# A change to a kernel

A Trainium2 kernel in Tile. Each change is traced through the code before it is run; then its result is given, and at the end why.

## The inputs

From the reference program:

~~~python
D_MODEL = 1024
BATCH = 1
SEQ = 256
DEPTH = 1
PLE_DIM = 256
N_DIFF_HEADS = 8
DIFF_HEAD_DIM = 64
DIFF_V_DIM = 2 * DIFF_HEAD_DIM
N_RET_HEADS = 4
RET_KEY_DIM = 128
RET_VAL_DIM = 2 * RET_KEY_DIM
D_FF = 4 * D_MODEL
Q_BLOCK = 128
RET_CHUNK = 128
EPS = 1e-6
DIFF_QK_W = N_DIFF_HEADS * 2 * DIFF_HEAD_DIM
DIFF_V_W = N_DIFF_HEADS * DIFF_V_DIM
RET_QK_W = N_RET_HEADS * RET_KEY_DIM
RET_V_W = N_RET_HEADS * RET_VAL_DIM
IN_SPLITS = (DIFF_QK_W, DIFF_QK_W, DIFF_V_W,
             RET_QK_W, RET_QK_W, RET_V_W, RET_V_W,
             D_MODEL, D_MODEL)
D_IN = sum(IN_SPLITS)
D_MIX = D_MODEL
MLA_HEADS = 8
MLA_NOPE = 64
MLA_ROPE = 32
MLA_V = 64
MLA_Q_RANK = 384
MLA_KV_RANK = 256
ROPE_BASE = 10000.0
MOBA_HEADS = 8
MOBA_HEAD_DIM = 64
MOBA_BLOCK = 256
MOBA_TOPK = 3
D_FF_2 = 2816
FFN_RES = 0.5
NEG_INF = -1e30
IN_SPLITS_2 = (MLA_Q_RANK, MLA_KV_RANK, MLA_ROPE,
             MOBA_HEADS * MOBA_HEAD_DIM, MOBA_HEADS * MOBA_HEAD_DIM, MOBA_HEADS * MOBA_HEAD_DIM)
def setup_inputs(seed=0):
    out = dict(first_inputs(seed))
    for name, value in second_inputs(seed + 1).items():
        if name != "x":
            out[name + "_2"] = value
    return out
def setup_inputs(seed=0):
    import zlib
    import numpy as np
    out = dict(_drawn_inputs(seed))
    spreads = {}
    factors = {'g_mix': 2.747,
     'lam_k1': 4.012,
     'lam_q2': 4.191,
     'g_diff_sub': 6.138,
     'g_ret_sub': 8.0,
     'g_mlp': 3.106,
     'g_ple': 200.0,
     'ffn1_norm_2': 6.52,
     'mix_norm_2': 6.453,
     'mla_q_norm_2': 8.0,
     'mla_kv_norm_2': 8.0,
     'ffn2_norm_2': 7.572,
     'final_norm_2': 20.45}
    for name, (base, spread) in spreads.items():
        noise = np.random.default_rng([zlib.crc32(name.encode()), seed]).standard_normal(out[name].shape)
        drawn = base * np.exp(spread * noise) if base else spread * noise
        out[name] = __import__('jax').numpy.asarray(drawn.astype(out[name].dtype))
    for name, factor in factors.items():
        out[name] = (out[name] * factor).astype(out[name].dtype)
    return out
~~~

## The kernel

This version passes the check below. Parts that the changes do not touch are left out, as marked.

~~~python
import math
from collections import deque
from contextlib import ExitStack
import numpy as np
import concourse.bacc as bacc
import concourse.bass as bass
import concourse.tile as tile
from concourse import mybir
from concourse.bass_utils import run_bass_kernel_spmd
F32 = mybir.dt.float32
F32R = mybir.dt.float32r
I32 = mybir.dt.int32
AF = mybir.ActivationFunctionType
OP = mybir.AluOpType
AX = mybir.AxisListType
S = 256
D = 1024
EPS = 1e-6
BIG = 1e32
LAM_INIT = 0.8 - 0.6 * math.exp(0.0)
SLOPES = [2.0 ** -(h + 1) for h in range(8)]
MLA_SCALE = 96.0 ** -0.5
RET_SCALE = 128.0 ** -0.5
N_RAW = 3
N_HL = 5
N_R = 12
L_PLE = 2
L_MIX = 3
L_FFN = 3
Y1 = 0
Y2 = 2
Y3 = 2
N_WARM = 6
N_L = 4
N_P = 2
N_F = 10
class Pair:
    def __init__(self, hi, lo):
        self.hi, self.lo = hi, lo
class Banks:
    def __init__(self, ps, name):
        self.tiles = [ps.tile([128, 512], F32, name=f"{name}_{b}") for b in range(2)]
    def __getitem__(self, key):
        return self.tiles[key[1]][(key[0],) + key[2:]]
class Net:
    def __init__(self, nc, tc, ctx, I, out):
        self.nc, self.tc, self.I, self.out = nc, tc, I, out
        self.sb = ctx.enter_context(tc.tile_pool(name="sb", bufs=1))
        self.tmp = ctx.enter_context(tc.tile_pool(name="tmp", bufs=2))
        self.ps = ctx.enter_context(tc.tile_pool(name="ps", bufs=1, space=bass.MemoryType.PSUM))
        ctx.enter_context(tc.manual_schedule())
        self.raw = [self.sb.tile([128, 2048], F32, name=f"raw{i}") for i in range(N_RAW)]
        self.wh = [self.sb.tile([128, 1024], F32R, name=f"wh{i}") for i in range(N_HL)]
        self.wl = [self.sb.tile([128, 1024], F32R, name=f"wl{i}") for i in range(N_HL)]
        self.rfree = deque(self.sb.tile([128, 1024], F32R, name=f"r{i}") for i in range(N_R))
        self.ffree = deque(self.sb.tile([128, 1024], F32, name=f"f{i}") for i in range(N_F))
        self.G = [Banks(self.ps, f"g{i}") for i in range(2)]
        self.B01 = Banks(self.ps, "b01")
        self.B2 = self.ps.tile([128, 512], F32, name="b2")
        self.B3 = self.ps.tile([128, 512], F32, name="b3")
        self.ng = 0
        self.nsmall = 0
        self.pieces = []
        self.units = []
        self.queue = deque()
        self.active = []
        self.wait = 0
        self.held = set()
        self.Lfree = deque(self.sb.tile([128, 2, 384], F32, name=f"L{i}") for i in range(N_L))
        self.pfree = deque(self.sb.tile([128, 2, 384], F32, name=f"pT{i}") for i in range(N_P))
    def R(self):
        self.minr = min(getattr(self, "minr", 99), len(self.rfree) - 1)
        return self.rfree.popleft()
    def Fs(self):
        self.minf = min(getattr(self, "minf", 99), len(self.ffree) - 1)
        return self.ffree.popleft()
    def freeR(self, *ts):
        self.rfree.extend(ts)
    def freeF(self, *ts):
        self.ffree.extend(ts)
    def small(self, n, dt=F32):
        self.nsmall += 1
        return self.sb.tile([128, n], dt, name=f"sm{self.nsmall}")
    def few(self, n, dt=F32):
        return self.tmp.tile([128, 8], dt, name="few", tag="few", bufs=96)[:, :n]
    def pair(self, n):
        hs = [self.R() for _ in range((n + 3) // 4)]
        ls = [self.R() for _ in range((n + 3) // 4)]
        p = Pair([hs[t // 4][:, t % 4 * 256:t % 4 * 256 + 256] for t in range(n)],
                 [ls[t // 4][:, t % 4 * 256:t % 4 * 256 + 256] for t in range(n)])
        p.slots = hs + ls
        p.hs, p.ls = hs, ls
        return p
    def mm(self, out, a, b, start, stop):
        self.nc.tensor.matmul(out, a, b, start=start, stop=stop, skip_group_check=True)
    def mm3(self, out, ah, al, bh, bl, start, stop):
        self.mm(out, ah, bh, start, False)
        self.mm(out, ah, bl, False, False)
        self.mm(out, al, bh, False, stop)
    def tr(self, out, a, n=128):
        self.nc.tensor.transpose(out, a, self.ident[:n, :n])
    def act(self, out, a, f=AF.Copy, **k):
        self.nc.scalar.activation(out, a, f, **k)
    def tt(self, out, a, b, op):
        self.nc.vector.tensor_tensor(out, a, b, op=op)
    def ts(self, out, a, s1, s2, op0, op1=None):
        if op1 is None:
            self.nc.vector.tensor_scalar(out, a, s1, None, op0=op0)
        else:
            self.nc.vector.tensor_scalar(out, a, s1, s2, op0=op0, op1=op1)
    def stt(self, out, a, s, b, op0, op1):
        self.nc.vector.scalar_tensor_tensor(out, a, s, b, op0=op0, op1=op1)
    def sub_hi(self, lo, z, hi):
        self.tt(lo, z, hi.bitcast(F32), OP.subtract)
# ... lines 115 to 138 left out
    def piece(self, parts, units):
        p = len(self.pieces)
        self.pieces.append(parts)
        for i, (off, size, u) in enumerate(units):
            u["piece"], u["off"], u["size"] = p, off, size
            u["last"] = i == len(units) - 1
            self.units.append(u)
    def dma_piece(self, p, part=None):
        if p >= len(self.pieces):
            return
        raw = self.raw[p % N_RAW]
        for src, off, a, pitch, c0, n in self.pieces[p]:
            dst = raw[:, off:off + a * pitch].rearrange("p (a b) -> p a b", b=pitch)[:, :, c0:c0 + n]
            k = slice(0, a) if part is None else slice(part * (a // 2), (part + 1) * (a // 2))
            self.nc.sync.dma_start(dst[:, k, :], src[:, k, :])
    def wsrc(self, j):
        u = self.units[j]
        n = u["size"]
        return (self.raw[u["piece"] % N_RAW][:, u["off"]:u["off"] + n],
                self.wh[j % N_HL][:, :n], self.wl[j % N_HL][:, :n])
    def split_hi(self, upto):
        while self.nhi <= min(upto, len(self.units) - 1):
            src, hi, _ = self.wsrc(self.nhi)
            self.act(hi, src)
            self.nhi += 1
    def split_lo(self, upto):
        while self.nlo <= min(upto, len(self.units) - 1):
            src, hi, lo = self.wsrc(self.nlo)
            self.sub_hi(lo, src, hi)
            u = self.units[self.nlo]
            if u["last"]:
                self.dma_piece(u["piece"] + N_RAW)
            self.nlo += 1
    @staticmethod
    def wap(w, r0, nk, c0, n):
        return w[r0:r0 + 128 * nk, c0:c0 + n].rearrange("(k p) n -> p k n", p=128)
    def unit(self, pe, pre=None, post=None):
        return {"pe": pe, "pre": pre, "post": post}
    def run_units(self):
        held = deque()
        for i, u in enumerate(self.units):
            self.at = i
# ... lines 181 to 189 left out
            if u["post"]:
                held.append(u["post"])
            while held and (self.xstat or not getattr(held[0], "scaled", False)):
                held.popleft()()
    def launch(self, gen, gap=1, when=None):
        self.queue.append((gen, gap, when, self.at + 2))
    def step(self):
        for g in list(self.active):
            try:
                next(g)
            except StopIteration:
                self.active.remove(g)
        self.wait -= 1
        while self.queue and self.wait <= 0:
# ... lines 204 to 208 left out
            next(gen)
            self.active.append(gen)
    def now(self, gen):
        self.active.append(gen)
    def want(self, *banks):
        while self.held & set(banks):
            yield
    def get(self, free):
        while not free:
            yield
        return free.popleft()
    def drain(self, cond):
        n = 0
        while not cond():
            self.at += 1
            self.step()
            n += 1
            assert n < 200, "tasks do not end"
        self.drained = getattr(self, "drained", 0) + n
    def ws_pe(self, outs, act, kts, first, last, n=512):
        def pe(hi, lo):
            js, ts = range(len(kts)), range(n // 128)
            for j, t in ([(j, t) for t in ts for j in js] if last else [(j, t) for j in js for t in ts]):
                c = slice(j * n + t * 128, j * n + t * 128 + 128)
                a, kt = act(), kts[j]
                self.mm3(outs()[t], hi[:, c], lo[:, c], a.hi[kt], a.lo[kt],
                         first and j == 0 and t % 2 == 0, last and j == len(kts) - 1)
        return pe
    def as_pe(self, outs, act, kts, n, first, last, blocks=(0, 1)):
        def pe(hi, lo):
            a = act()
            for j, kt in enumerate(kts):
                for b in blocks:
                    t = slice(b * 128, b * 128 + 128)
                    c = slice(j * n, j * n + n)
                    o = outs()[b]
                    self.mm(o, a.hi[kt][:, t], hi[:, c], first and j == 0, False)
                    self.mm(o, a.hi[kt][:, t], lo[:, c], False, False)
                    self.mm(o, a.lo[kt][:, t], hi[:, c], False, last and j == len(kts) - 1)
        return pe
    def gemm(self, w, act, c0, kind, post, kts=range(8), r0=0, pre=None, n=512, scaled=False, per=None, halves=False):
        kts = list(kts)
        st = {}
        def begin():
            if pre:
                pre()
            st["g"] = self.G[self.ng % 2]
            self.ng += 1
        def outs():
            g = st["g"]
            if kind == "ws":
                return [g[:, t // 2, t % 2 * 256:t % 2 * 256 + 256] for t in range(4)]
            return [g[:, b, :n] for b in range(2)]
        def end():
            post(st["g"])
        end.scaled = scaled
        if halves:
            for h in range(2):
                def outs2(h=h):
                    return [st["g"][:, h, t * 256:t * 256 + 256] for t in range(2)]
                def end2(h=h):
                    post(st["g"], h)
                end2.scaled = scaled
                us = []
                for i in range(2):
                    f = self.ws_pe(outs2, act, kts[4 * i:4 * i + 4], i == 0, i == 1, 256)
                    us.append((1024 * i, 1024, self.unit(f, begin if h == i == 0 else None, end2 if i else None)))
                self.piece([(self.wap(w, r0 + 128 * kts[0], 8, c0 + 256 * h, 256), 0, 8, 256, 0, 256)], us)
            return
        per = per or (2 if n > 256 else 4)
        units = []
        for i in range(0, len(kts), per):
            ks = kts[i:i + per]
            first, last = i == 0, i + per >= len(kts)
            f = (self.ws_pe(outs, act, ks, first, last) if kind == "ws"
                 else self.as_pe(outs, act, ks, n, first, last))
            units.append((ks, self.unit(f, begin if first else None, end if last else None)))
        for i in range(0, len(units), 2):
            two = units[i:i + 2]
            ks = [k for u in two for k in u[0]]
            us, off = [], 0
            for kk, u in two:
                us.append((off, len(kk) * n, u))
                off += len(kk) * n
            self.piece([(self.wap(w, r0 + 128 * ks[0], len(ks), c0, n), 0, len(ks), n, 0, n)], us)
    def prologue(self):
        nc, sb, I = self.nc, self.sb, self.I
        x = I["x"]
        xt = [self.Fs(), self.Fs()]
        def load_x(h):
            for b in range(2):
                c = slice(h * 512, h * 512 + 512)
                nc.sync.dma_start(xt[b][:, c], x[0, b * 128:b * 128 + 128, c])
# ... lines 302 to 305 left out
        rows0 = sb.tile([8, 128], F32, name="rows0")
        rows = sb.tile([62, 128], F32, name="rows")
        def load_gain(name, n, dst):
            nc.sync.dma_start(dst, bass.AP(tensor=I[name].tensor, offset=I[name].offset, ap=[[128, n], [1, 128]]))
# ... lines 310 to 325 left out
        self.ones = sb.tile([128, 128], F32, name="ones")
        nc.gpsimd.memset(self.ones, 1.0)
        self.ident = sb.tile([128, 128], F32, name="ident")
# ... lines 329 to 331 left out
        self.g = sb.tile([128, 70], F32, name="gains")
        self.rb = sb.tile([128, 256], F32, name="rb")
        self.rb1 = sb.tile([128, 256], F32, name="rb1")
        self.diag = sb.tile([128, 2, 128], F32, name="diag")
        self.acc = [sb.tile([128, 256], F32, name=f"acc{i}") for i in range(2)]
# ... lines 337 to 340 left out
        gm = self.gc("g_mix")
        banks = [self.B01[:, 0], self.B01[:, 1], self.B2, self.B3] + [self.G[1][:, i % 2, i // 2 * 256:] for i in range(4)]
        def warm(n):
            for _ in range(n):
                self.mm(self.G[0][:, 0, 0:128], self.ones, self.ones, True, True)
        def transposes(ts):
            for t in ts:
                for b in range(2):
                    self.tr(banks[t][:, b * 128:b * 128 + 128], xt[b][:, t * 128:t * 128 + 128])
        warm(4)
        transposes(range(2))
        nc.tensor.transpose(self.B3[:, 504:512], rows0, self.ident[:8, :8])
        self.act(self.g[:, 0:8], self.B3[:, 504:512])
        transposes(range(2, 4))
        transposes(range(4, 8))
# ... lines 356 to 364 left out
        def stats():
            yield
            for i in range(2):
                x1 = self.xT[1].rearrange("p (a b c) -> p a b c", b=2, c=256)[:, :, i, :]
                self.act(x1, self.G[1][:, i].rearrange("p (a c) -> p a c", c=256))
            junk = self.Fs()
            ss, ms = self.few(2), self.few(2)
            self.act(junk, xt[0], AF.Square, accum_out=ss[:, 0:1])
            yield
            self.act(junk, xt[1], AF.Square, accum_out=ss[:, 1:2])
            yield
            self.ts(ms, ss, 1.0 / D, EPS, OP.mult, OP.add)
            self.rsqrt(ms, 2, self.r)
            self.make_diag()
            self.freeF(junk, *xt)
            for t in range(4):
                self.act(self.xtile(t), banks[t][:, 0:256])
# ... lines 382 to 393 left out
    def gc(self, name):
        r0 = self.gcol[name][0]
        return lambda t: self.g[:, r0 + t:r0 + t + 1]
    def rest_of_prologue(self):
        nc, sb, I = self.nc, self.sb, self.I
        s1, s2 = self.Fs(), self.Fs()
        self.dm = sb.tile([128, 384], F32, name="dm")
# ... lines 401 to 409 left out
        self.pt = sb.tile([128, 2, 256], F32, name="p_tok")
# ... lines 411 to 423 left out
        self.tt(lp, lv[:, 0::2, :], lv[:, 1::2, :], OP.mult)
        nc.vector.tensor_reduce(ls, lp, axis=AX.X, op=OP.add)
        le = self.few(2)
        self.act(le, ls, AF.Exp)
# ... lines 428 to 436 left out
        self.decay = sb.tile([128, 4, 384], F32, name="decay")
# ... lines 438 to 441 left out
    def positions(self):
        nc, sb = self.nc, self.sb
        f = self.Fs()
        posr, pk, neg = f.bitcast(I32)[:, 0:256], f[:, 256:512], f[:, 512:896]
        posc, pq = self.few(2, I32), self.small(2)
        P = self.I["positions_2"]
# ... lines 448 to 451 left out
        yield
        nc.vector.tensor_copy(pq, posc)
        nc.vector.tensor_copy(pk, posr)
        self.dm2, self.mask = self.decay[:, 0, :], self.decay[:, 1, :]
        for c, k, b in ((slice(0, 128), slice(0, 128), 0), (slice(128, 384), slice(0, 256), 1)):
# ... lines 457 to 477 left out
        self.CC = sb.tile([128, 2, 32], F32, name="rope_cos")
        self.SS = sb.tile([128, 2, 32], F32, name="rope_sin")
# ... lines 480 to 487 left out
    def causal(self, t, fill):
        for c in (slice(0, 128), slice(256, 384)):
            self.nc.gpsimd.affine_select(t[:, c], t[:, c], pattern=[[-1, 128]], compare_op=OP.is_ge, fill=fill,
                                         base=0, channel_multiplier=1)
    def make_diag(self, r=None):
        r = self.r if r is None else r
        for b in range(2):
            self.ts(self.diag[:, b, :], self.ident, r[:, b:b + 1], None, OP.mult)
    def bcast(self, rb):
        self.mm(self.B3[:, 256:512], self.ones, self.diag.rearrange("p a b -> p (a b)"), True, True)
        self.act(rb, self.B3[:, 256:512])
    def mean_sq(self, a, o):
        for b in range(2):
            self.mm(o[:, b:b + 1], a[:, b * 128:b * 128 + 128], self.mean_col, True, True)
# ... lines 502 to 520 left out
    def add_up(self, a, cs):
        for i, c in enumerate(cs[1:]):
            self.nc.gpsimd.tensor_tensor(a, a if i else cs[0], c, op=OP.add)
    def chain(self, ts, weighted=False, late=2):
# ... lines 525 to 527 left out
        for _ in range(late):
            yield
        yield from self.want("B3")
        o, ms = self.B3[:, 0:4], self.few(4)
        for i in range(2 if weighted else 1):
            self.mean_sq(self.acc[i], o[:, 2 * i:2 * i + 2])
# ... lines 534 to 541 left out
        yield
        yield from self.want("B3")
        self.bcast(self.rb)
        self.xstat = True
        if weighted:
            self.make_diag(self.r1)
            yield
            yield
            yield from self.want("B3")
            self.bcast(self.rb1)
            gf = self.gc("g_final")
# ... lines 553 to 558 left out
    def xtile(self, t):
        return self.xT[t // 4][:, t % 4 * 256:t % 4 * 256 + 256]
# ... lines 561 to 574 left out
    def group_tiles(c, h=None):
        return range(4 * c, 4 * c + 4) if h is None else range(4 * c + 2 * h, 4 * c + 2 * h + 2)
    def drop_x(self):
        if self.xn.slots:
            self.freeR(*self.xn.slots)
            self.xn.slots = []
    def lo_x(self, t, g):
        self.stt(self.nx.lo[t], self.xtile(t), g(t), self.nx.hi[t].bitcast(F32), OP.mult, OP.subtract)
    def rb2(self, rb=None):
        rb = self.rb if rb is None else rb
        return rb[:, None, :].to_broadcast([128, 2, 256])
    @staticmethod
    def v2(ap):
        return ap.rearrange("p (a b) -> p a b", b=256)
    def split2(self, zs, hi, lo):
        for _ in self.split2_later(zs, hi, lo):
            pass
    def split2_later(self, zs, hi, lo):
        cs = [slice(0, 512), slice(512, 1024)]
        for z, c in zip(zs, cs):
            self.act(hi[:, c], z)
        yield
        for z, c in zip(zs, cs):
            self.sub_hi(lo[:, c], z, hi[:, c])
    def ev_rows(self, g, scale=None):
        f = self.Fs()
        for b in range(2):
            z = self.v2(f[:, b * 512:b * 512 + 512])
            if scale is None:
                self.tt(z, self.v2(g[:, b]), self.rb2(), OP.mult)
            else:
                self.stt(z, self.v2(g[:, b]), scale, self.rb2(), OP.mult, OP.mult)
        return f
    def ev_tok(self, g, f=AF.Copy):
        s = self.Fs()
        for b in range(2):
            self.act(s[:, b * 512:b * 512 + 512], g[:, b], f, scale=self.r[:, b:b + 1])
        return s
    def block1_mix(self):
        w = self.I["w_in"][0]
        X = lambda: self.xn
        self.qa, self.ka, self.va = {}, {}, {}
        def qk(dst, key, c0, scale=None):
            def post(g):
                dst[key] = self.ev_rows(g, scale)
            self.gemm(w, X, c0, "ws", post, scaled=True)
        def vv(dst, key, c0, after=None):
            def post(g):
                dst[key] = self.ev_tok(g)
                if after:
                    after()
            self.gemm(w, X, c0, "as", post, scaled=True)
# ... lines 627 to 637 left out
        def heads(i):
            def go():
                self.dY[i] = self.Fs()
                if i == 0:
                    self.ya, self.yr = self.pair(8), self.pair(8)
                for l in range(4):
                    self.launch(self.diff_head(i, l), 3)
                self.launch(self.diff_norm(i), 1, lambda: self.dn[i] == 4)
            return go
# ... lines 647 to 652 left out
        def rets():
            for c in range(2):
                self.rY[c] = self.Fs()
            for h in range(4):
                self.launch(self.ret_head(h), 2)
            self.launch(self.ret_norm(), 1, lambda: self.rn == 4 and len(self.rg) == 2)
        vv(self.ret, "v1", 4608, rets)
        def gr(c):
            def post(g):
                self.rg[c] = self.ev_tok(g, AF.Silu)
            self.gemm(w, X, 5120 + 512 * c, "as", post)
# ... lines 664 to 668 left out
        def gate(key, c0, drop=False):
            def sigmoid(f):
                self.act(f, f, AF.Sigmoid)
                yield
            def post(g):
                self.gate[key] = self.ev_rows(g)
                self.now(sigmoid(self.gate[key]))
                if drop:
                    self.drop_x()
            self.gemm(w, X, c0, "ws", post)
# ... lines 679 to 683 left out
        def post_r(c):
            def post(g):
                f = self.gate["r", c]
                for b in range(2):
                    s = slice(b * 512, b * 512 + 512)
                    self.tt(f[:, s], f[:, s], g[:, b], OP.mult)
            return post
        def post_a(c):
            def post(g):
                f, a = self.gate["r", c], self.gate["a", c]
                hi, lo = self.mix.hs[c], self.mix.ls[c]
                for b in range(2):
                    s = slice(b * 512, b * 512 + 512)
                    self.tt(a[:, s], a[:, s], g[:, b], OP.mult)
                    self.tt(a[:, s], a[:, s], f[:, s], OP.add)
                self.split2([a[:, 0:512], a[:, 512:1024]], hi, lo)
                self.freeF(f, a)
                if c == 1:
                    self.freeR(*self.ya.slots, *self.yr.slots)
            return post
        def need(cond):
            return lambda: self.drain(cond)
        for c in range(2):
            self.gemm(self.I["w_branch_ret"][0], yr, 512 * c, "ws", post_r(c), pre=need(lambda: self.rfin))
        def need_a():
            self.drain(lambda: self.dfin[0] and self.dfin[1])
            if not hasattr(self, "mix"):
                self.mix = self.pair(8)
        for c in range(2):
            self.gemm(self.I["w_branch_diff"][0], ya, 512 * c, "ws", post_a(c), pre=need_a)
        def post_o(c):
            def post(g, h=None):
                def add(t):
                    i = t % 4
                    self.tt(self.xtile(t), self.xtile(t), g[:, i // 2, i % 2 * 256:i % 2 * 256 + 256], OP.add)
                ts = self.group_tiles(c, h)
                self.new_x(ts, add, self.gc("g_mlp"))
                if ts[-1] == 7:
                    self.freeR(*self.mix.slots)
                self.now(self.chain(ts))
            return post
        for c in range(2):
            self.gemm(self.I["w_out"][0], lambda: self.mix, 512 * c, "ws", post_o(c), halves=c == 1)
    def scores(self, q, k):
        for e in range(2):
            self.mm(self.B01[:, e, 0:128], q[e][:, 0:128], k[e][:, 0:128], True, True)
        for e in range(2):
            self.mm(self.B01[:, e, 128:384], q[e][:, 128:256], k[e], True, True)
    def softmax(self, logits, L):
        logits(L)
        nm, s, rs = self.few(4), self.few(4), self.few(4)
        for b, c in ((0, slice(0, 128)), (1, slice(128, 384))):
            self.nc.vector.tensor_reduce(nm[:, 2 * b:2 * b + 2], L[:, :, c], axis=AX.X, op=OP.max, negate=True)
        yield
        for b, c in ((0, slice(0, 128)), (1, slice(128, 384))):
# ... lines 739 to 741 left out
        yield
        self.nc.vector.reciprocal(rs, s)
        return rs
    def probsT(self, ps, src, dst):
        for i in range(3):
            self.tr(ps[:, i * 128:i * 128 + 128], src[:, i * 128:i * 128 + 128])
        self.act(dst, ps[:, 0:384])
    def values(self, o, n, pT, v):
        for qb, ks in ((0, (0,)), (1, (0, 1))):
            for kb in ks:
                t = slice(qb * 128, qb * 128 + 128) if kb == 0 else slice(256, 384)
                self.mm(o[:, qb * n:qb * n + n], pT[:, t], v(kb), kb == 0, kb == qb)
    def diff_head(self, i, l):
        h = 4 * i + l
        c = slice(l * 256, l * 256 + 256)
        rows = (slice(0, 64), slice(64, 128))
        L = yield from self.get(self.Lfree)
        yield from self.want("B01")
        self.scores([self.qa[i][r, c] for r in rows], [self.ka[i][r, c] for r in rows])
        def logits(L):
            for e in range(2):
                self.stt(L[:, e], self.dm, -SLOPES[h], self.B01[:, e, 0:384], OP.mult, OP.add)
        rs = yield from self.softmax(logits, L)
        rl = self.few(2)
        self.ts(rl, rs[:, 1::2], self.lam[:, 0:1], None, OP.mult)
        for b, cc in ((0, slice(0, 128)), (1, slice(128, 384))):
            self.ts(L[:, 1, cc], L[:, 1, cc], rl[:, b:b + 1], None, OP.mult)
            self.stt(L[:, 0, cc], L[:, 0, cc], rs[:, 2 * b:2 * b + 1], L[:, 1, cc], OP.mult, OP.subtract)
        yield
        yield
        pT = yield from self.get(self.pfree)
        yield from self.want("B2")
        self.probsT(self.B2, L[:, 0], pT[:, 0])
        self.Lfree.append(L)
        yield
        yield from self.want("B3")
        o = self.B3[:, 0:256]
        self.values(o, 128, pT[:, 0], lambda kb: self.va[i][:, kb * 512 + l * 128:kb * 512 + l * 128 + 128])
        self.pfree.append(pT)
        Y = self.dY[i][:, c]
        self.act(Y, o)
        junk = self.tmp.tile([128, 256], F32, name="jk", tag="jk", bufs=2)
        for b in range(2):
            bs = slice(b * 128, b * 128 + 128)
            self.act(junk[:, bs], Y[:, bs], AF.Square, accum_out=self.dss[i][:, 2 * l + b:2 * l + b + 1])
        self.dn[i] += 1
    def split_rows(self, o, g, hi, lo):
        for a, gc, h in zip(o, g, hi):
            self.act(h, a, scale=gc)
        yield
        for a, gc, h, l in zip(o, g, hi, lo):
            self.stt(l, a, gc, h.bitcast(F32), OP.mult, OP.subtract)
    def diff_norm(self, i):
        self.freeF(self.qa[i], self.ka[i], self.va[i])
        ms = self.few(8)
        self.ts(ms, self.dss[i], 1.0 / 128, EPS, OP.mult, OP.add)
        r = self.rsqrt(ms, 8, self.dss[i])
        yield
        Y = self.dY[i]
        for l in range(4):
            for b in range(2):
                s = Y[:, l * 256 + b * 128:l * 256 + b * 128 + 128]
                self.ts(s, s, r[:, 2 * l + b:2 * l + b + 1], None, OP.mult)
        yield
        yield
        for p in range(2):
            yield from self.want("B2")
            self.held.add("B2")
            for l in (2 * p, 2 * p + 1):
                for b in range(2):
                    self.tr(self.B2[:, l % 2 * 256 + b * 128:l % 2 * 256 + b * 128 + 128],
                            Y[:, l * 256 + b * 128:l * 256 + b * 128 + 128])
            t = 4 * i + 2 * p
            yield from self.split_rows([self.B2[:, 0:256], self.B2[:, 256:512]], [self.gd[:, 0:1]] * 2,
                                       self.ya.hi[t:t + 2], self.ya.lo[t:t + 2])
            self.held.remove("B2")
            yield
        self.freeF(Y)
        self.dfin[i] = True
    def ret_head(self, h):
        c = slice(h * 256, h * 256 + 256)
        q, k = self.ret["q"][:, c], self.ret["k"][:, c]
        p = self.B2
        pT = yield from self.get(self.pfree)
        yield from self.want("B2")
        self.mm(p[:, 0:256], k[:, 0:128], q, True, True)
        self.mm(p[:, 256:384], k[:, 128:256], q[:, 128:256], True, True)
        self.stt(pT[:, 0], p[:, 0:384], RET_SCALE, self.decay[:, h, :], OP.mult, OP.mult)
        yield
        yield
        yield from self.want("B3")
        o = self.B3
        v = self.ret[f"v{h // 2}"]
        self.values(o, 256, pT[:, 0], lambda kb: v[:, kb * 512 + h % 2 * 256:kb * 512 + h % 2 * 256 + 256])
        self.pfree.append(pT)
        Y = self.rY[h // 2][:, h % 2 * 512:h % 2 * 512 + 512]
        self.act(Y, o)
        junk = self.tmp.tile([128, 256], F32, name="jk", tag="jk", bufs=2)
        for b in range(2):
            self.act(junk, Y[:, b * 256:b * 256 + 256], AF.Square, accum_out=self.rss[:, 2 * h + b:2 * h + b + 1])
        self.rn += 1
    def ret_norm(self):
        self.freeF(*self.ret.values())
        ms = self.few(8)
        self.ts(ms, self.rss, 1.0 / 256, EPS, OP.mult, OP.add)
        r = self.rsqrt(ms, 8, self.rss)
        yield
        def scale(h):
            for b in range(2):
                s = self.rY[h // 2][:, h % 2 * 512 + b * 256:h % 2 * 512 + b * 256 + 256]
                g = self.rg[h // 2][:, b * 512 + h % 2 * 256:b * 512 + h % 2 * 256 + 256]
                self.stt(s, s, r[:, 2 * h + b:2 * h + b + 1], g, OP.mult, OP.mult)
        scale(0)
        yield
        gr = self.gc("g_ret_sub")
        for h in range(4):
            if h < 3:
                scale(h + 1)
            yield from self.want("B3")
            self.held.add("B3")
            Y = self.rY[h // 2][:, h % 2 * 512:h % 2 * 512 + 512]
            o = [self.B3[:, j * 256:j * 256 + 256] for j in range(2)]
            for j in range(2):
                for b in range(2):
                    self.tr(o[j][:, b * 128:b * 128 + 128], Y[:, b * 256 + j * 128:b * 256 + j * 128 + 128])
            yield from self.split_rows(o, [gr(2 * h), gr(2 * h + 1)], self.yr.hi[2 * h:2 * h + 2],
                                       self.yr.lo[2 * h:2 * h + 2])
            self.held.remove("B3")
            yield
        self.freeF(*self.rY.values(), *self.rg.values())
        self.rfin = True
    def down_tiles(self):
        return [self.B01[:, t // 2, t % 2 * 256:t % 2 * 256 + 256] for t in range(4)] + \
               [(self.B2, self.B3)[t // 2][:, t % 2 * 256:t % 2 * 256 + 256] for t in range(4)]
    def down(self, w, i, r0, act, nk, first, last, post):
        for c in range(2):
            us = []
            if last and c == 1 and nk == 4:
                for h in range(2):
                    f = self.ws_pe(lambda h=h: self.down_tiles()[4 + 2 * h:6 + 2 * h], act, range(4), first, last, 256)
                    us.append((h * 1024, 1024, self.unit(f, None, lambda h=h: post(1, h))))
                self.piece([(self.wap(w, r0, nk, 512 + 256 * h, 256), 1024 * h, nk, 256, 0, 256) for h in range(2)], us)
                continue
            for j in range(0, nk, 2):
                f = self.ws_pe(lambda c=c: self.down_tiles()[4 * c:4 * c + 4], act, [j, j + 1],
                               first and j == 0, last and j + 2 == nk)
                p = (lambda c=c: post(c)) if j + 2 == nk else None
                us.append((j * 512, 1024, self.unit(f, None, p)))
            self.piece([(self.wap(w, r0, nk, 512 * c, 512), 0, nk, 512, 0, 512)], us)
    def split_free(self, f, hh):
        yield from self.split2_later([f[:, 0:512], f[:, 512:1024]], hh.hs[0], hh.ls[0])
        self.freeF(f)
# ... lines 894 to 896 left out
        def up(i):
            def post(g):
                hh = self.h[i] = self.pair(4)
                f = self.ev_rows(g)
                zs = [f[:, 0:512], f[:, 512:1024]]
                for z in zs:
                    self.stt(z, z, 0.0, z, OP.max, OP.mult)
                self.now(self.split_free(f, hh))
            self.gemm(w1, lambda: self.xn, 512 * i, "ws", post, scaled=True)
        def dn(i):
            def post(c, h=None):
                if c == 1 and h != 0:
                    self.freeR(*self.h[i].slots)
                if i == 7:
                    tiles = self.down_tiles()
                    ts = self.group_tiles(c, h)
                    self.new_x(ts, lambda t: self.tt(self.xtile(t), self.xtile(t), tiles[t], OP.add), self.gc("g_ple"))
                    self.now(self.chain(ts))
            self.down(w2, i, 512 * i, lambda: self.h[i], 4, i == 0, i == 7, post)
# ... lines 916 to 923 left out
    def also(f, g):
        def both():
            if f:
                f()
            g()
        return both
    def side_of_ffn(self):
        self.now(self.p_split())
        self.now(self.positions())
    def p_split(self):
        slot = self.R()
        self.pp = Pair([slot[:, 0:256], slot[:, 256:512]], [slot[:, 512:768], slot[:, 768:1024]])
        self.pp_slot = slot
        g = self.G[self.ng % 2]
        self.ng += 1
        for j in range(2):
            for b in range(2):
                self.tr(g[:, 0, j * 256 + b * 128:j * 256 + b * 128 + 128], self.pt[:, b, j * 128:j * 128 + 128])
        self.act(slot[:, 0:512], g[:, 0])
        yield
        self.sub_hi(slot[:, 512:1024], g[:, 0], slot[:, 0:512])
    def ple(self):
        self.pw = {}
        def post_p(c):
            def post(g):
                f = self.pw[c] = self.Fs()
                for b in range(2):
                    self.act(f[:, b * 512:b * 512 + 512], g[:, b])
                if c == 1:
                    self.freeR(self.pp_slot)
            return post
# ... lines 955 to 966 left out
                def add(t):
                    if t % 2 == 0:
                        b = t % 4 // 2
                        self.tt(sg[b], sg[b], f[:, b * 512:b * 512 + 512], OP.mult)
                        x = self.xT[c][:, b * 512:b * 512 + 512]
                        self.tt(x, x, sg[b], OP.add)
# ... lines 973 to 981 left out
    def swiglu(self, pre, g_next, final=False):
# ... lines 983 to 985 left out
        def silu(f, n=1024):
            self.act(f[:, 0:n], f[:, 0:n], AF.Silu)
            yield
            for c in range(0, n, 512):
                self.tt(self.v2(f[:, c:c + 512]), self.v2(f[:, c:c + 512]), self.rb2(), OP.mult)
        def gate(i):
            def post(g):
                f = sg[i] = self.ev_rows(g)
                self.now(silu(f))
            self.gemm(wg, lambda: self.xn, 512 * i, "ws", post, scaled=True)
        def up(i):
            def post(g):
                hh = self.h[i] = self.pair(4)
                f = sg[i]
                for b in range(2):
                    s = slice(b * 512, b * 512 + 512)
                    self.tt(f[:, s], f[:, s], g[:, b], OP.mult)
                self.now(self.split_free(f, hh))
            self.gemm(wu, lambda: self.xn, 512 * i, "ws", post)
        def both():
            st = {}
            def begin():
                st["g"] = self.G[self.ng % 2]
                self.ng += 1
            def outs():
                return [st["g"][:, t // 2, t % 2 * 256:t % 2 * 256 + 256] for t in range(4)]
            def post():
                self.now(later(st["g"]))
            def later(g):
                hh = self.h[5] = self.pair(2)
                f = self.Fs()
                self.tt(self.v2(f[:, 0:512]), self.v2(g[:, 0]), self.rb2(), OP.mult)
                yield
                yield from silu(f, 512)
                self.tt(f[:, 0:512], f[:, 0:512], g[:, 1], OP.mult)
                yield
                self.act(hh.hs[0][:, 0:512], f[:, 0:512])
                yield
                self.sub_hi(hh.ls[0][:, 0:512], f[:, 0:512], hh.hs[0][:, 0:512])
                self.freeF(f)
            for i in range(2):
                us = []
                for j in range(2):
                    k = 4 * i + 2 * j
                    f = self.ws_pe(outs, lambda: self.xn, [k, k + 1], k == 0, k == 6)
                    us.append((j * 1024, 1024, self.unit(f, begin if k == 0 else None, post if k == 6 else None)))
                self.piece([(self.wap(wg, 512 * i, 4, 2560, 256), 0, 4, 512, 0, 256),
                            (self.wap(wu, 512 * i, 4, 2560, 256), 0, 4, 512, 256, 256)], us)
# ... lines 1034 to 1037 left out
            def post(c):
                if c == 1:
                    self.freeR(*self.h[i].slots)
                if i == 5:
                    assert self.x1_done
                    tiles = self.down_tiles()
                    for ts in [range(4)] if c == 0 else [range(4, 6), range(6, 8)]:
                        self.new_x(ts, lambda t: self.stt(self.xtile(t), tiles[t], 0.5, self.xtile(t), OP.mult, OP.add),
                                   self.gc(g_next))
                        self.now(self.chain(ts, late=L_MIX))
# ... lines 1048 to 1057 left out
    def down_final(self, wd, i, nk):
        def outs(c):
            return lambda: [self.B01[:, c, :], (self.B2, self.B3)[c]]
        if i < 5:
            for c in range(2):
                us = []
                for j in range(0, nk, 2):
# ... lines 1065 to 1068 left out
                    p = (lambda: self.freeR(*self.h[i].slots)) if i < 4 and c == 1 and j + 2 == nk else None
                    us.append((j * 512, 1024, self.unit(f, None, p)))
                self.piece([(self.wap(wd, 512 * i, nk, 512 * c, 512), 0, nk, 512, 0, 512)], us)
            return
        self.put_off = [[], []]
        def fin():
            self.fss = self.small(4)
            for c in range(2):
                self.finish(0, c)
            for c in range(2):
                for f, hi, lo in self.put_off[c]:
                    f(hi, lo)
                self.finish(1, c)
# ... lines 1082 to 1084 left out
    def first_block(self, outs, i, kts, c):
        def pe(hi, lo):
            self.as_pe(outs, lambda: self.h[i], kts, 512, False, i == 5, (0,))(hi, lo)
            self.put_off[c].append((self.as_pe(outs, lambda: self.h[i], kts, 512, False, i == 5, (1,)), hi, lo))
        return pe
    def finish(self, b, c):
        f, ss = self.xtok[b], self.fss[:, 2 * b + c:2 * b + c + 1]
        cs = [slice(0, 512), slice(512, 1024)]
        s = cs[c]
        o = self.B01[:, c, :] if b == 0 else (self.B2, self.B3)[c]
        self.stt(f[:, s], o, 0.5, f[:, s], OP.mult, OP.add)
        self.act(self.xsq[:, s], f[:, s], AF.Square, accum_out=ss)
# ... lines 1097 to 1108 left out
        def put_out():
            self.stt(f[:, s], f[:, s], r, self.grow[:, s], OP.mult, OP.mult)
            self.nc.sync.dma_start(self.out[0, rows, s], f[:, s])
# ... lines 1112 to 1134 left out
    def block2_mix(self):
        w = self.I["w_in_2"][0]
        X = lambda: self.xn
# ... lines 1138 to 1142 left out
        def post_c(c):
            def post(g):
                for b in range(2):
                    if c == 0:
                        self.cF[b] = self.Fs()
                    self.act(self.cF[b][:, c * 336:c * 336 + 336], g[:, b, 0:336])
                if c == 1:
                    self.now(self.latents())
            return post
# ... lines 1152 to 1154 left out
        def uq(i):
            def post(g):
                f = self.mla["qF", i] = self.Fs()
                for b in range(2):
                    self.act(f[:, b * 384:b * 384 + 384], g[:, b, 0:384], scale=self.rq[:, b:b + 1])
                self.now(self.rope(f))
            self.gemm(wq, lambda: self.cq, 384 * i, "as", post, kts=range(3), n=384,
                      pre=lambda: self.drain(lambda: self.latent))
        def ukv(i):
            def post(g):
# ... lines 1165 to 1167 left out
                for b in range(2):
# ... lines 1169 to 1173 left out
                    self.act(v, kv[:, :, 64:128], scale=self.rkv[:, b:b + 1])
                    self.nc.vector.tensor_copy(fk[:, :, 64:96], self.kr[:, b, None, :].to_broadcast([128, 4, 32]))
                if i == 1:
                    self.freeR(*self.cT)
# ... lines 1178 to 1180 left out
        def moba():
            for j in range(4):
                self.launch(self.attn_pair(j, "moba"))
        def post_m(key, scale):
            def post(g):
                self.m[key] = self.ev_rows(g, scale)
                if key == "k":
                    moba()
            return post
        def post_mv(g):
            self.drop_x()
            self.m["v"] = self.ev_tok(g)
# ... lines 1193 to 1203 left out
            def begin():
                if k == 0:
                    for c in range(2):
                        st[c] = self.G[self.ng % 2]
                        self.ng += 1
                self.drain(lambda: (("mla", "moba")[k // 4], k % 4) in self.adone)
            def pe(hi, lo):
                o = self.oT[k // 4]
                for t in range(8):
                    c, p = slice(t * 128, t * 128 + 128), st[t // 4][:, t % 4 // 2, t % 2 * 256:t % 2 * 256 + 256]
                    self.mm3(p, hi[:, c], lo[:, c], o.hi[k % 4], o.lo[k % 4], k == 0 and t % 2 == 0, k == 7)
            def post():
                for c in range(2):
                    self.post_o2(c, st[c])
# ... lines 1218 to 1221 left out
    def post_o2(self, c, g):
        def add(t):
            i = t % 4
            self.tt(self.xtile(t), self.xtile(t), g[:, i // 2, i % 2 * 256:i % 2 * 256 + 256], OP.add)
        for ts in [range(4)] if c == 0 else [range(4, 6), range(6, 8)]:
            self.new_x(ts, add, self.gc("ffn2_norm_2"))
            self.now(self.chain(ts, late=L_FFN))
        if c == 1:
            self.freeR(*self.oT[0].slots, *self.oT[1].slots)
            self.now(self.x_tokens())
    def latents(self):
        ss, ms = self.few(4), self.few(4)
        junk = self.Fs()
        for b in range(2):
            self.act(junk[:, 0:384], self.cF[b][:, 0:384], AF.Square, scale=self.r[:, b:b + 1], accum_out=ss[:, b:b + 1])
            self.act(junk[:, 384:640], self.cF[b][:, 384:640], AF.Square, scale=self.r[:, b:b + 1],
                     accum_out=ss[:, 2 + b:3 + b])
        yield
# ... lines 1240 to 1244 left out
        def tiles(ts, o, bank):
            yield from self.want(bank)
            self.held.add(bank)
            for t, p in zip(ts, o):
                for b in range(2):
                    self.tr(p[:, b * 128:b * 128 + 128], self.cF[b][:, t * 128:t * 128 + 128])
            yield from self.split_rows(o, [gs[t] for t in ts], [his[t] for t in ts], [los[t] for t in ts])
            self.held.remove(bank)
        yield from tiles((0, 1), [self.B2[:, 0:256], self.B2[:, 256:512]], "B2")
        self.ts(ms[:, 0:2], ss[:, 0:2], 1.0 / 384, EPS, OP.mult, OP.add)
# ... lines 1255 to 1259 left out
        self.cq, self.ckv = Pair(his[:3], los[:3]), Pair(his[3:], los[3:])
        yield from tiles((2, 3), [self.B3[:, 0:256], self.B3[:, 256:512]], "B3")
        yield from tiles((4,), [self.B01[:, 0, 0:256]], "B01")
        self.latent = True
        yield
        kr = self.kr = self.sb.tile([128, 2, 32], F32, name="kr")
        t1, t2 = (junk[:, i:i + 64].rearrange("p (b c) -> p b c", c=32) for i in (0, 64))
        for b in range(2):
            self.ts(t1[:, b], self.cF[b][:, 640:672], self.r[:, b:b + 1], None, OP.mult)
# ... lines 1269 to 1271 left out
        self.tt(kr, t1, t2, OP.add)
        self.freeF(junk, *self.cF.values())
    def rope(self, f):
        t = self.tmp.tile([128, 4, 32], F32, name="rt", tag="rt")
        for b in range(2):
            v = f[:, b * 384:b * 384 + 384].rearrange("p (h c) -> p h c", c=96)
            x, x1, x2 = v[:, :, 64:96], v[:, :, 64:80], v[:, :, 80:96]
            C = self.CC[:, b, None, :].to_broadcast([128, 4, 32])
# ... lines 1280 to 1286 left out
    def attn_pair(self, j, kind):
        if kind == "mla":
            qf, kf = self.mla["qF", j // 2], self.mla["kF", j // 2]
            T = self.Fs()
            yield from self.want("B2", "B3")
            for e in range(2):
                p = (self.B2, self.B3)[e]
                for i, f in enumerate((qf, kf)):
                    for b in range(2):
                        c = b * 384 + (j % 2 * 2 + e) * 96
                        self.tr(p[0:96, i * 256 + b * 128:i * 256 + b * 128 + 128], f[:, c:c + 96])
                self.act(T[0:96, e * 512:e * 512 + 512], p[0:96, :])
            yield
            if j % 2:
                self.freeF(qf, kf)
            q, k = ([T[0:96, e * 512 + i:e * 512 + i + 256] for e in range(2)] for i in (0, 256))
            v, key = self.mla["v"], 0
            def logits(L):
                for e in range(2):
                    self.stt(L[:, e], self.B01[:, e, 0:384], MLA_SCALE, self.mask, OP.mult, OP.add)
        else:
            c = slice(j * 256, j * 256 + 256)
            rows = (slice(0, 64), slice(64, 128))
            q, k = ([self.m[n][r, c] for r in rows] for n in "qk")
            v, key = None, 1
            def logits(L):
                for e in range(2):
                    self.stt(L[:, e], self.dm2, -SLOPES[2 * j + e], self.B01[:, e, 0:384], OP.mult, OP.add)
        L = yield from self.get(self.Lfree)
        yield from self.want("B01")
        self.scores(q, k)
        if kind == "mla":
            self.freeF(T)
        rs = yield from self.softmax(logits, L)
        for _ in range(Y1):
            yield
        pT = yield from self.get(self.pfree)
        while v is None:
            v = self.m.get("v")
            if v is None:
                yield
        yield from self.want("B2", "B3")
        for e in range(2):
            self.probsT((self.B2, self.B3)[e], L[:, e], pT[:, e])
        self.Lfree.append(L)
        for _ in range(Y2):
            yield
        if key not in self.oT:
            self.oT[key] = self.pair(4)
        o = self.oT[key]
        yield from self.want("B2")
        p = self.B2[:, 0:256].rearrange("p (b e d) -> p b e d", e=2, d=64)
        for b, ks in ((0, (0,)), (1, (0, 1))):
            for e in range(2):
                for kb in ks:
                    t = slice(b * 128, b * 128 + 128) if kb == 0 else slice(256, 384)
                    self.mm(p[:, b, e], pT[:, e, t], v[:, kb * 512 + j * 128 + e * 64:kb * 512 + j * 128 + e * 64 + 64],
                            b == e == kb == 0, kb == b)
        self.pfree.append(pT)
        y = self.tmp.tile([128, 256], F32, name="jk", tag="jk", bufs=2)
        self.tt(y.rearrange("p (n d) -> p n d", d=64), self.B2[:, 0:256].rearrange("p (n d) -> p n d", d=64),
                rs[:, :, None].to_broadcast([128, 4, 64]), OP.mult)
        for _ in range(Y3):
            yield
        yield from self.want("B3")
        self.held.add("B3")
        z = self.B3[:, 0:256]
        for b in range(2):
            self.tr(z[:, b * 128:b * 128 + 128], y[:, b * 128:b * 128 + 128])
        self.act(o.hi[j], z)
        yield
        self.sub_hi(o.lo[j], z, o.hi[j])
        self.held.remove("B3")
        self.adone.add((kind, j))
        if kind == "mla":
            self.mla["n"] += 1
            if self.mla["n"] == 4:
                self.freeF(self.mla["v"])
        else:
            self.nmo += 1
            if self.nmo == 4:
                self.freeF(*self.m.values())
    def build(self):
        self.oT = {}
        self.block1_mix()
        self.relu_ffn()
        self.ple()
        self.swiglu("ffn1", "mix_norm_2")
        self.block2_mix()
        self.swiglu("ffn2", None, final=True)
        self.prologue()
        self.run_units()
NAMES = [
    "x", "p", "g_mix", "w_in", "lam_q1", "lam_k1", "lam_q2", "lam_k2", "g_diff_sub", "g_ret_sub", "w_branch_diff",
    "w_branch_ret", "w_out", "g_mlp", "w_ff1", "w_ff2", "g_ple", "w_ple_gate", "w_ple", "g_final", "positions_2",
    "ffn1_norm_2", "ffn1_w_gate_2", "ffn1_w_up_2", "ffn1_w_down_2", "mix_norm_2", "w_in_2", "mla_q_norm_2",
    "mla_w_uq_2", "mla_kv_norm_2", "mla_w_ukv_2", "w_out_2", "ffn2_norm_2", "ffn2_w_gate_2", "ffn2_w_up_2",
    "ffn2_w_down_2", "final_norm_2"]
def build(nc, tc, I, out):
    with ExitStack() as ctx:
        Net(nc, tc, ctx, I, out).build()
def kernel(**inputs):
    nc = bacc.Bacc("TRN2", target_bir_lowering=False, num_devices=1)
    arrays, aps = {}, {}
    for name in NAMES:
        a = np.ascontiguousarray(inputs[name])
        arrays[f"in_{name}"] = a
        aps[name] = nc.dram_tensor(f"in_{name}", a.shape, mybir.dt.from_np(a.dtype), kind="ExternalInput").ap()
    out = nc.dram_tensor("out", (1, S, D), F32, kind="ExternalOutput").ap()
    with tile.TileContext(nc) as tc:
        build(nc, tc, aps, out)
    r = run_bass_kernel_spmd(nc, [arrays], core_ids=[0])
    return r.results[0]["out"]
~~~

## The check

Each version is built for the chip and then run in the instruction-level simulator with its race detector on. The run must end, and the outputs must be finite and agree with the reference within bounds. A version can fail by a data race, a semaphore race, a deadlock, NaN or inf, wrong values, a read of memory that it has not written, or a refusal by the build. The simulator fills memory that was never written with NaN and refuses most reads of bytes that still belong to an earlier tile. Tile gives a tile its slot at its first write; tiles of one tag take their slots in the order in which the code first writes them, while other ready work may be reordered; a deadlock over slots is found when the kernel is built.

## Change 1, to the kernel above

~~~diff
--- before.py
+++ after.py
@@ -27,8 +27,8 @@
 L_PLE = 2
 L_MIX = 3
 L_FFN = 3
-Y1 = 0
-Y2 = 2
+Y1 = 2
+Y2 = 1
 Y3 = 2
 N_WARM = 6
 N_L = 4
~~~

### Trace

1. One hunk, two constants. `Y1` goes from 0 to 2: two extra yields in `attn_pair` after `softmax` and before `pfree` is taken. `Y2` goes from 2 to 1: one yield fewer between `probsT` and `values`. These touch how long `L`, `pT` and `rs` live, when `y` is written, and when B2 and B3 are used. No shape, index, operand or engine changes.

2. Where each delay sits. A mla pair takes `T` and yields once. Both kinds then take `L`, fill B01 by `scores`, and run `logits` with no yield between. `softmax` yields twice. Counting from `scores` at step 0, `probsT` fell at step 2 and now falls at 4. `values` moves from 4 to 5, and the transposes of `y` move from 6 to 7, when nothing stalls.

3. Does any PSUM content survive across the changed yields? B01 is written by `scores` and read by `logits` in one step. `probsT` writes B2 and B3, and `self.act(dst, ps[:, 0:384])` reads each within the call. `values` fills B2 and `self.tt(y...` reads it before the `Y3` yields. Only `z` in B3 lives over a yield, and `self.held.add("B3")` covers it. The moved yields therefore lie where no bank holds live data, and Tile orders the engines' accesses to the banks.

4. `L` slots: `N_L = 4`. A task takes one at 0 and returns it at 4, after `self.Lfree.append(L)`. With one start per step, tasks 1 to 4 hold slots at steps 0 to 3. At step 4 task 1, earlier in `active`, returns its slot before task 5 asks. Under a stall, `get` yields until a slot is free. The old `L`'s reads precede the next writes in program order, so the reuse is an ordinary tracked dependency.

5. `pT` slots: `N_P = 2`. The slot is taken at 4 and returned at 5, so the hold shrinks from two steps to one. Could holders starve others? A holder waits only for `m["v"]` or for unheld banks, never for another `L` or `pT`. A moba task waiting for `v` now arrives two steps later, so it tends to wait less. The gemm order is partly left out; the printed `post_mv` sets `v` without asking for `pT`. No circular wait appears.

6. The `jk` tag has two buffers, and `y` must survive `Y3 = 2` yields. Does denser use of `values` put three `y` tiles in flight? Take `probsT` at t, t+1, t+2. The `y` writes fall at t+1, t+2, t+3. Task 1 transposes at t+3, before task 3 in the list writes its `y` at t+3. A fourth task's `probsT` at t+3 finds B3 held and yields.

7. Following B3: task 1 releases it at t+4 after `sub_hi`, and task 2, next in the list, takes it. Task 3 takes it at t+5 and releases at t+6, where task 4 may go on. At most two `y` tiles are unread when a third is written. The window is the same as under `Y2 = 2`, where four tasks enter before the first hold. The slot order stays sound while tasks keep their launch order.

8. `few` has 96 buffers, and `rs` lives one step longer. Each pair allocates three tiles; eight pairs make 24, and `latents` adds six. Rotation through 96 within a task's life does not follow from the printed lines.

9. The free lists: `T` is released at `scores`, before `Y1`, so its life is not lengthened directly. `mla["v"]` and the `m` tiles return about one step later, after the last pair. The `oT` pair is taken one step later, when no fewer R slots need be free. Is a `popleft` on an empty deque possible? Ten F slots carry, among others, the two of `xT`, up to four `qF`/`kF`, `v`, some `T` and three `m`; the exact overlap depends on omitted launch lines in `ukv` and `block2_mix`. A one-step shift is a small risk there.

10. Consumption: the output unit's `begin` drains until `(kind, k % 4)` is in `adone`, set after `o.lo[j]` is written. One added step per pair stays far below the `n < 200` assertion. No unit can read `oT` early.

11. Weighing: values are unchanged, only issue positions move. The riskiest access is `y` in the two `jk` slots; it is closed by the B3 hold and list order in steps 6 and 7. Slot-list exhaustion remains a slim possibility. The forecast is a pass.

Verdict before the run: it passes the check (chance of passing: 88 in 100).

### Result

The version deadlocked.

~~~text
DeadlockException: Deadlock detected!
Tile jk_7879 (needed by I-7880, InstTensorTensor from kernel.py::105) is waiting for a slot of tag 'jk' (without tag= or offset=, a tile's tag is its name) of pool 'tmp' (bufs=2); all of that tag's slots are held by jk_7820, jk_7828.
If the tiles on a line above must be live at the same time, raise bufs= for their tag or give some of them another tag.
  line 1396, in kernel: with tile.TileContext(nc) as tc:
~~~

## Trying a fix

The multiply into `jk_7879` (`I-7880`) is the third live `y`; `jk_7820` and `jk_7828` still await their transposes, issued later. Those two numbers lie eight apart: the earlier multiply and six `values` matmuls fit, so two pairs wrote `y` in one step. Steps 6 and 7 assumed staggered entry, but `want` reserves nothing, so two waiting pairs can run `probsT` together at s. With `Y2 = 1` both write `y` and return `pT` at s+1; the next pair runs `probsT` there and writes `y` at s+2, before the first transposes at s+3. `Y2 = 1` set it off. The repair must bound unread `y` to two. `N_P = 2` does so if `pT` returns after `y` is transposed; more `jk` buffers would cost SBUF. The printed `junk` uses never cross a yield.

~~~diff
--- before.py
+++ after.py
@@ -1343,5 +1343,4 @@
                     self.mm(p[:, b, e], pT[:, e, t], v[:, kb * 512 + j * 128 + e * 64:kb * 512 + j * 128 + e * 64 + 64],
                             b == e == kb == 0, kb == b)
-        self.pfree.append(pT)
         y = self.tmp.tile([128, 256], F32, name="jk", tag="jk", bufs=2)
         self.tt(y.rearrange("p (n d) -> p n d", d=64), self.B2[:, 0:256].rearrange("p (n d) -> p n d", d=64),
@@ -1354,4 +1353,5 @@
         for b in range(2):
             self.tr(z[:, b * 128:b * 128 + 128], y[:, b * 128:b * 128 + 128])
+        self.pfree.append(pT)
         self.act(o.hi[j], z)
         yield
~~~

Every pair with an unread `y` now holds one of two `pT` slots, so a third `y` is written only after an earlier one's transposes are in program order. A holder waits only for banks whose holders end one step later, so no circle of slots forms. Space is unchanged. Later pairs keep `L`, and mla pairs waiting for `L` keep `T`, some steps longer; an empty `ffree` is the main risk, since launch lines are left out. A pass is likely. Chance of passing: 83 in 100.

The patched version passed the check.

The run confirms that returning `pT` behind the transposes clears the slot deadlock with both constants kept; it was not run on a chip. It cures the fault and gives up the early return of `pT`, so a third pair's `probsT` no longer overlaps two unread `y`. No run tried `Y2 = 1` alone, and the lines that launch the mla pairs are left out, so the share of `Y1`, and what brought two pairs to `probsT` in one step, stay open. "A holder waits only for banks" is false: `while v is None` also waits while holding `pT`. The sentence that the printed `junk` uses never cross a yield holds only for the tiles of tag `jk`; the `junk` of `stats` and of `latents` is an `Fs` slot and does cross one, without touching the `jk` slots.

## Why change 1 failed

Under `tc.manual_schedule()` each engine keeps the written order, and a tag's slot comes back only at its tile's last use, so a `y` write that finds no free slot holds up everything written after it on VectorE, and the build deadlocks if PE work written ahead of the first one's transposes waits for any of that. `want` only tests `held`, so the number of writers is set by `pT`. Before the change, a hold of two steps, as long as `Y3`, let the first pair's transposes come ahead of a third write.

On a chip. The build stops while the instructions are being ordered, so no program exists and nothing reaches a chip.

The trace in hindsight. Step 6 asked the right question, about three `y` tiles in two slots, but took `probsT` at t, t+1, t+2, one task per step. Nothing enforces that spacing: `step` runs every active generator.

Step 7 then concluded that at most two `y` tiles are unread. Its claim that the window is the same as under `Y2 = 2` leaves out the `pT` slots, which spaced the writers there.

Step 5 noted that the `pT` hold shrinks but asked only whether holders could starve others. Two slots held for two steps had limited writers to about two per two steps, roughly the life of a `y`; held for one step they allow up to four. That spacing was never a guarantee; the patched version makes the hold cover the life of `y`. Step 11 rested on the false closure. Step 3's treatment of the banks is not contradicted by the message.

To carry over. When a change shortens how long a task holds one pooled buffer, recount the tiles alive in the next tag with several tasks released in the same step, because the earlier hold may have been the only limit on writers whose releases are issued later.
